# A change to a kernel

A Trainium2 kernel in raw Bass. Each change is traced through the code before it is run; then its result is given, and at the end why.

## The inputs

From the reference program:

~~~python
D_MODEL = 1024
BATCH = 1
SEQ = 256
DEPTH = 1
DEC_BATCH = 1
DEC_SEQ = 64
PAST_LEN = 512
CHUNK = 64
N_META = 16
Q_BLOCK = 128
M_HEADS = 4
M_DK = D_MODEL // M_HEADS
M_DV = D_MODEL // M_HEADS
M_QK = M_HEADS * M_DK
M_V = M_HEADS * M_DV
CONV_W = 4
A_HEADS = 8
NOPE_DIM = 128
ROPE_DIM = 64
V_HEAD = 128
Q_LORA = 3 * D_MODEL // 8
KV_LORA = D_MODEL // 4
ROPE_THETA = 10000.0
ATTN_SCALE = (NOPE_DIM + ROPE_DIM) ** -0.5
N_EXPERTS = 32
TOP_K = 4
D_FF = D_MODEL
SWIGLU_LIMIT = 7.0
SWIGLU_ALPHA = 1.702
MOE_BLOCK = 128
EPS = 1e-6
IN_SIZES = (2 * M_QK, M_V, M_V, M_HEADS, M_HEADS, Q_LORA, KV_LORA, ROPE_DIM, D_MODEL, D_MODEL)
IN_SPLITS = tuple(int(s) for s in np.cumsum(IN_SIZES)[:-1])
D_IN = int(sum(IN_SIZES))
kernel_name = 'hybrid_mlstm_mla_moe_stream_step'
~~~

The reference program's inputs, by name, type and shape:

~~~text
x_prompt: float32 [1, 256, 1024]
x_sample: float32 [1, 64, 1024]
cache_kv_latent: float32 [1, 1, 512, 256]
cache_k_rope: float32 [1, 1, 512, 64]
state_mlstm_C: float32 [1, 1, 4, 256, 256]
state_mlstm_n: float32 [1, 1, 4, 256]
state_mlstm_m: float32 [1, 1, 4]
state_conv: float32 [1, 1, 3, 2048]
meta_tokens: float32 [16, 1024]
g_mix_norm: float32 [1, 1024]
w_in: float32 [1, 1024, 6856]
b_if: float32 [1, 8]
w_conv: float32 [1, 4, 2048]
b_conv: float32 [1, 2048]
g_mh_norm: float32 [1, 1024]
w_proj_a: float32 [1, 1024, 1024]
g_q_norm: float32 [1, 384]
g_kv_norm: float32 [1, 256]
w_uq: float32 [1, 384, 1536]
w_uk: float32 [1, 256, 8, 128]
w_uv: float32 [1, 256, 8, 128]
w_proj_b: float32 [1, 1024, 1024]
w_out: float32 [1, 1024, 1024]
g_ffn_norm: float32 [1, 1024]
w_router: float32 [1, 1024, 32]
b_router: float32 [1, 32]
w_gate_up: float32 [1, 32, 1024, 2048]
b_gate_up: float32 [1, 32, 2048]
w_down: float32 [1, 32, 1024, 1024]
b_down: float32 [1, 32, 1024]
g_final_norm: float32 [1024]
~~~

## The kernel

This version passes the check below. Parts that the changes do not touch are left out, as marked.

~~~python
import concourse.bass as bass
import numpy as np
from concourse import mybir
from contextlib import ExitStack
F32 = mybir.dt.float32
I32 = mybir.dt.int32
U32 = mybir.dt.uint32
ALU = mybir.AluOpType
ACT = mybir.ActivationFunctionType
AX = mybir.AxisListType
D = 1024
KD = D // 128
TS, TM, TX = 64, 16, 256
TP = TM + TX
NT = TS + TP
PAST = 512
ROWS = [(0, 128), (128, 128), (256, NT - 256)]
CHUNKS = [(0, 64), (64, 16)] + [(80 + 64 * c, 64) for c in range(4)]
# ... lines 19 to 21 left out
NE, TOPK, BLK = 32, 4, 64
# ... lines 23 to 25 left out
EPS = 1e-6
# ... lines 27 to 36 left out
VEC = [("g_mix_norm", 8), ("b_conv", 16), ("w_conv", 64), ("g_mh_norm", 8), ("g_q_norm", 3), ("g_kv_norm", 2),
       ("state_mlstm_n", 8), ("g_ffn_norm", 8), ("state_conv", 48), ("b_i", 1), ("b_f", 1), ("state_mlstm_m", 1)]
VEC_AT = {name: sum(n for _, n in VEC[:j]) for j, (name, _) in enumerate(VEC)}
VEC_N = sum(n for _, n in VEC)
def constants():
    c = np.zeros((128, CONST_N), np.float32)
# ... lines 43 to 45 left out
    put("ident", np.eye(128))
    put("ones", np.ones((128, 128)))
    put("below", np.triu(np.ones((128, 128)), 1))
    half = ROPE // 2
    pos = np.concatenate([TM + PAST + np.arange(TS), np.arange(TP)]).astype(np.float32)
    freq = np.float32(10000.0) ** (-np.arange(half, dtype=np.float32) / np.float32(half))
    ang = (pos[None, :] * freq[:, None].astype(np.float32)).astype(np.float32)
    put("cos", np.concatenate([np.cos(ang), np.cos(ang)] * 2))
    put("sin", np.concatenate([-np.sin(ang), np.sin(ang)] * 2))
    put("swap", np.kron(np.eye(2), np.roll(np.eye(ROPE), half, axis=0)))
    mask = np.zeros((64, NT))
    for c0, n in CHUNKS:
        mask[:, c0:c0 + n] = np.where(np.arange(64)[:, None] <= np.arange(n)[None, :], 0.0, NEG)
    put("mask", np.concatenate([mask, mask]))
    put("expert", np.tile(np.arange(NE), (128, 1)))
    put("block", np.tile(np.arange(NB1), (128, 1)))
    p = np.arange(128)[:, None]
    put("lane", p % 32)
    put("slot", np.tile(np.arange(BLK), (128, 1)))
    put("thr", np.tile(np.array([-1] + [BLK * n for n in range(1, 6)]), (128, 1)))
    first = np.repeat([c0 for c0, _ in ROWS], TOPK)[None, :]
    put("tok4", TOPK * (first + p - NT))
# ... lines 68 to 74 stand in the diff
UPSLOT, DNSLOT = [4, 5, 3, 0], [1, 2]
def by_chunk(pair, h, src):
    return [(pair[:, TS * h:TS * h + TS], src[:, 0:TS]),
# ... lines 78 to 92 left out
UPD = [0, 4, 1, 5, 2, 6, 3, 7]
def at_heads(g, m):
    return slice(64 * g, 64 * g + m)
# ... lines 96 to 107 stand in the diff
            if n < 6:
                j += [("sc", hp, n, p) for p in range(2 if n == 0 else 1)]
            if n == 1 and hp:
# ... lines 111 to 146 left out
def build(nc, i, o, x_rows_dram, y_rows_dram):
    with ExitStack() as ctx:
        def sb(name, shape, dt=F32):
            return ctx.enter_context(nc.sbuf_tensor(name, shape, dt))
        def sem(name):
# ... lines 152 to 156 left out
        r_qk = sb("r_qk", [128, 16 * (NT + 3)])
# ... lines 158 to 161 left out
        vec = sb("vec", [128, VEC_N])
# ... lines 163 to 168 left out
        mst = sb("mst", [4, 16])
# ... lines 170 to 180 left out
        def r3(ap, a):
            return ap.rearrange("p (a b) -> p a b", a=a)
        ident = cst("ident")
        scratch = ring[:, 4 * SLOT:6 * SLOT]
        x_raw = r3(scratch[:, 0:KD * NT], KD)
        xg_mix = r3(scratch[:, KD * NT:2 * KD * NT], KD)
        x_sq = scratch[:, 2 * KD * NT:3 * KD * NT]
        bd_rows = r_v[0:NE, 0:1024]
        xT = r3(r_xt[:, :], KD)
        qk = r3(r_qk[:, :], 16)
        vT = r3(r_v[:, :], KD)
        oT = r3(ring[:, 3 * SLOT:3 * SLOT + KD * NT], KD)
        cq = r3(r_kv[:, 0:1008], 3)
        lat = r3(r_kv[:, 1008:1680], 2)
        krT = r_kv[0:64, 1680:2016]
        kvrow = r3(r_kv[:, 2016:3296], 4)
# ... lines 197 to 203 stand in the diff
        r_x = r_v[:, 7 * NT:8 * NT]
        rows4 = r3(r_o[0:4, :], 8)
        R_IG, R_LF, R_B, R_A, R_DN, R_WK = (rows4[:, n, :] for n in range(6))
        R_MX, R_WI = wrow[:, 0, :], wrow[:, 1, :]
# ... lines 208 to 227 left out
        ovT = r3(r_o[:, :], KD)
        mixed = r3(r_kv[:, 0:KD * NT], KD)
        x1 = r3(r_c[:, 0:3072], 3)
        x2 = r3(r_qk[:, 0:3072], 3)
        x1T = r3(r_o[:, :], KD)
        g_ffn_b = r_v[:, 1216:2240]
        g_fin_b = r_xt[:, 0:1024]
        w_rt = r3(r_xt[:, 1024:1280], KD)
# ... lines 236 to 284 left out
        def up_w(k):
            at = UPSLOT[k // 2] * SLOT + 2 * D * (k % 2)
            return ring[:, at:at + 2 * D]
        def y_turn(t, r):
            n = 3 * r + t
            at = 4 * SLOT + D * n if n < 8 else 3 * SLOT + D * (n - 8)
            return ring[0:ROWS[t][1], at:at + D]
        def dn_w(j):
            at = DNSLOT[j // 2] * SLOT + 2 * D * (j % 2)
            return ring[:, at:at + 2 * D].rearrange("p (s f) -> p s f", s=2)
        V_GMIX, V_BCONV, V_WCONV, V_GMH, V_GQ, V_GKV, V_N0, V_GFFN = (VEC_AT[n] for n in (
            "g_mix_norm", "b_conv", "w_conv", "g_mh_norm", "g_q_norm", "g_kv_norm", "state_mlstm_n", "g_ffn_norm"))
        convst = r3(vec[:, VEC_AT["state_conv"]:VEC_AT["state_conv"] + 48], 3)
        b_i, b_f, m_first = (vec[0:4, VEC_AT[n]:VEC_AT[n] + 1] for n in ("b_i", "b_f", "state_mlstm_m"))
        banks = [ctx.enter_context(nc.psum_tensor(f"bank{b}", [128, 512], F32)) for b in range(8)]
        bank_full = [sem(f"bank_full{b}") for b in range(8)]
        bank_free = [sem(f"bank_free{b}") for b in range(8)]
# ... lines 302 to 306 left out
        def taken(eng, *name):
            n = JOB[name]
            eng.wait_ge(bank_free[n % 8], n // 8 + 1)
# ... lines 310 to 317 stand in the diff
        dn_in = [sem(f"dn_in{n}") for n in range(4)]
        (cq_ready, kv_ready, kr_ready, low_v, low_s, conv_done, sig_ready, qk_ready,
         tail_done, pad_set, ones_set, n_set, lg_d, lg_a, gates_x, gates4, wprev_ready, e_ready, q_scaled, hs_v, hs_s,
         hn_ready, q_ready, pmax, pnorm, mix_a, x1_ss, x1_v, x1_s, x2_ready, chosen_set, gate_x, gate_e, moe_tab,
         stored, stored_c) = map(sem, (
             "cq_ready", "kv_ready", "kr_ready", "low_v", "low_s", "conv_done",
             "sig_ready", "qk_ready", "tail_done", "pad_set", "ones_set", "n_set", "lg_d", "lg_a", "gates_x", "gates4",
             "wprev_ready", "e_ready", "q_scaled", "hs_v", "hs_s", "hn_ready", "q_ready", "pmax", "pnorm", "mix_a",
             "x1_ss", "x1_v", "x1_s", "x2_ready", "chosen_set", "gate_x", "gate_e", "moe_tab", "stored", "stored_c"))
        m_glu, gates_set, kr_in = sem("m_glu"), sem("gates_set"), sem("kr_in")
        root_set, num_clear = sem("root_set"), sem("num_clear")
        gates_out, mx_in, emat_set, wi_in = sem("gates_out"), sem("mx_in"), sem("emat_set"), sem("wi_in")
        w_rt_set, gT_full, gT_taken = map(sem, ("w_rt_set", "gT_full", "gT_taken"))
        (m_xrow, m_gath, m_xg, m_gt, m_sig, m_hid, m_yrow, m_gate, m_up, m_down, m_store, m_dve, m_pick, m_turn, m_hidT,
         fin_v, fin_ss, fin_s, fin_out, all_out) = map(sem, (
             "m_xrow", "m_gath", "m_xg", "m_gt", "m_sig", "m_hid", "m_yrow", "m_gate", "m_up", "m_down", "m_store",
             "m_dve", "m_pick", "m_turn", "m_hidT", "fin_v", "fin_ss", "fin_s", "fin_out", "all_out"))
        m_rows_in, m_read = sem("m_rows_in"), sem("m_read")
        x_sent, yrow_free = sem("x_sent"), sem("yrow_free")
        nblkT_set, cmpT_set, gates_norm, tab_d, idx_set, table_clear, be_set, idx_now = map(sem, (
            "nblkT_set", "cmpT_set", "gates_norm", "tab_d", "idx_set", "table_clear", "be_set",
            "idx_now"))
        bd_full, bd_free, pool_goes = sem("bd_full"), sem("bd_free"), sem("pool_goes")
        fin_y = [sem(f"fin_y{n}") for n in range(12)]
        fin_sum = sem("fin_sum")
        dve_step, act_step = sem("dve_step"), sem("act_step")
        def pslot(slot, n):
            return ring[:, slot * SLOT:slot * SLOT + n]
# ... lines 346 to 352 stand in the diff
        for n in range(2):
            in_at[f"v{n}"] = (2048 + 512 * n, 512)
            in_at[f"o{n}"] = (3072 + 512 * n, 512)
# ... lines 356 to 362 stand in the diff
            elif name[:2] in sq_w:
                PV[name] = r3(pslot(p, 4096), 8)
                c = int(name[2])
                loads[name] = [(PV[name], sq_w[name[:2]][:, :, 512 * c:512 * c + 512])]
            elif name[:2] == "uq":
                PV[name] = r3(pslot(p, 3 * 768), 3)
                c = int(name[2])
                loads[name] = [(PV[name], i["w_uq"][0].rearrange("(k p) c -> p k c", p=128)[
                    :, :, 768 * c:768 * c + 768])]
            else:
                v = pslot(p, 4096)
# ... lines 374 to 382 stand in the diff
        dn = i["w_down"][0].rearrange("e (j p s) f -> p e j (s f)", p=128, s=2)
# ... lines 384 to 399 stand in the diff
            panel("ukuv")
            sp.dma_start(cache_lat, i["cache_lat_t"]).then_inc(ld_cache, 16)
            sp.dma_start(cache_kr, i["cache_kr_t"]).then_inc(ld_cache, 16)
# ... lines 403 to 405 left out
            filled(sp, "cq", 2)
            panel("qk0")
# ... lines 408 to 410 left out
            filled(sp, "ckv", 1)
            panel("qk1")
            filled(sp, "qk", 3)
            panel("qk2")
            filled(sp, "qr", 1)
            panel("uq1")
            filled(sp, "qk", 7)
            panel("qk3")
# ... lines 419 to 450 left out
            sp.dma_start(g_ffn_b, i["g_ffn_norm"].broadcast_to([128, D])).then_inc(ld_late, 16)
# ... lines 452 to 485 left out
            for r in range(4):
# ... lines 487 to 490 left out
                for t, (c0, m) in enumerate(ROWS):
                    sp.dma_start(y_turn(t, r), y_rows_dram[8 * c0:8 * c0 + 8 * m, :].rearrange("(t h) d -> t (h d)", h=8)[
                        :, 1024 * r:1024 * r + 1024]).then_inc(fin_y[3 * r + t], 16)
            for t in range(3):
# ... lines 495 to 498 left out
                elif t == 1:
# ... lines 500 to 504 left out
        def _(pe):
            def begin(*name):
                n = JOB[name]
                if n >= 8:
                    pe.wait_ge(bank_free[n % 8], n // 8)
                return banks[n % 8]
            def end(ins, *name):
                ins.then_inc(bank_full[JOB[name] % 8], 1)
            def group(out, pairs, **kw):
                for n, (l, r) in enumerate(pairs):
                    ins = pe.matmul(out, l, r, start=(n == 0), stop=(n == len(pairs) - 1), **kw)
                return ins
            def turn(out, src):
                return pe.transpose(out, src, ident[0:src.shape[0], 0:src.shape[0]])
            def warm(b, n):
                for _ in range(n):
                    pe.matmul(b[:, 0:128], ident, ident, start=True, stop=True, skip_group_check=True)
            def project(name, panel, at, m, src=xT, kk=KD):
# ... lines 523 to 529 stand in the diff
                    pe.wait_ge(ld_first[k // 2], 32)
# ... lines 531 to 552 stand in the diff
            for name, lo, hi in (("ssq", 0, 3), ("ssk", 3, 5)):
                pe.wait_ge(cq_ready, hi)
                b = begin(name)
                end(group(b[:, 0:NT], [(cst("ones"), sq[:, k, :]) for k in range(lo, hi)]), name)
            pe.wait_ge(kr_in, 1)
            b = begin("krs")
            end(group(b[0:64, 0:NT], [(cst("swap", 64)[:, 0:64], kr_raw)]), "krs")
            def fill(name):
# ... lines 561 to 566 left out
                project(name, panel, 128 * (n % 4), 128, {"ya": oT, "yb": ovT}.get(kind, xT))
            pe.wait_ge(xt_ready, KD)
            fill(("qk", 0))
            def keys_turned():
                pe.wait_ge(kv_ready, 2)
                pe.wait_ge(kr_ready, 1)
                for t, (c0, m) in enumerate(KEYS):
                    b = begin("kvrow", t)
# ... lines 575 to 580 stand in the diff
                    for q, row in enumerate((R_A, R_DN, R_WK)):
                        at = 12 * c + 4 * q
                        ins = turn(b[0:m, at:at + 4], row[:, c0:c0 + m])
                end(ins, "cols")
            def values_out(hp):
                for c in range(6):
                    taken(pe, "ol", hp, c)
                for h in (0, 1):
                    b = begin("ov", hp, h)
                    at = 128 * (2 * hp + h)
                    end(group(b[:, 0:NT], [(PV["uv"][:, r, at:at + 128], olat[:, r, h, :]) for r in (0, 1)]),
                        "ov", hp, h)
            def keys_back(c):
                c0, m = CHUNKS[c]
                q0 = qcol(c0)
                for s in range(2):
                    b = begin("krow", c, s)
                    for k in range(4):
                        ins = turn(b[0:m, 128 * k:128 * k + 128], qk[:, 8 + 4 * s + k, q0:q0 + m])
                    end(ins, "krow", c, s)
            def values_back(c):
                c0, m = CHUNKS[c]
                q0 = qcol(c0)
                for s in range(2):
                    b = begin("vrow", c, s)
                    for k in range(4):
                        ins = turn(b[0:m, 128 * k:128 * k + 128], vT[:, 4 * s + k, c0:c0 + m])
                    end(ins, "vrow", c, s)
                b = begin("s", c)
                for p in range(2):
                    for j in range(2):
                        for g in range(2):
                            h = p + 2 * g
                            ins = pe.matmul(b[at_heads(g, m), 64 * p:64 * p + m], qk[:, 8 + 2 * h + j, q0:q0 + m],
                                            qk[:, 2 * h + j, q0:q0 + m], start=(j == 0), stop=(j == 1),
                                            skip_group_check=True)
                end(ins, "s", c)
            panel_here(pe, "ukuv")
            for hp in range(4):
                w = f"uq{hp // 2}"
                panel_here(pe, w)
                for h in (0, 1):
                    at = 192 * (2 * (hp % 2) + h)
                    project(("qn", hp, h), w, at, 128, cq, 3)
                b = begin("qr", hp)
                for k in range(3):
                    for h in (0, 1):
                        at = 192 * (2 * (hp % 2) + h) + 128
                        ins = pe.matmul(b[64 * h:64 * h + 64, 0:NT], PV[w][:, k, at:at + 64], cq[:, k, :], start=(k == 0),
                                        stop=(k == 2), skip_group_check=True)
# ... lines 631 to 636 stand in the diff
                end(group(b[:, 0:NT], [(cst("swap"), qx)]), "qrs", hp)
                for h in (0, 1):
                    taken(pe, "qn", hp, h)
                for n in range(4):
                    h, r = n // 2, n % 2
                    b = begin("ql", hp, n)
                    end(group(b[:, 0:NT], [(PV["uk"][:, 2 * hp + h, 128 * r:128 * r + 128], qn[:, h, :])]), "ql", hp, n)
# ... lines 644 to 647 left out
                if hp == 0:
                    pe.wait_ge(ld_cache, 48)
                    for t in range(4):
                        taken(pe, "kvrow", t)
                def scores(hp, c):
                    c0, m = CHUNKS[c]
# ... lines 654 to 657 left out
                    for p, (kl, k0, n, kr_) in enumerate(parts):
                        b = begin("sc", hp, c, p)
                        end(group(b[0:2 * m, 0:n], [(ql_[r], kl[:, r, k0:k0 + n]) for r in (0, 1)]
                                  + [(qr_, kr_[:, k0:k0 + n])]), "sc", hp, c, p)
                def key_tiles(c):
                    if c == 0:
                        return [(0, k, 128, cache_row[:, k, :]) for k in range(4)] + [(1, 4, TS, kvrow[:, 3, :])]
                    n = sum(CHUNKS[c]) - TS
                    return [(0, k, min(128, n - 128 * k), kvrow[:, k, :]) for k in range((n + 127) // 128)]
# ... lines 667 to 814 left out
            def count(t):
                n = ROWS[t][1]
                pe.wait_ge(chosen_set, t + 1)
                pe.matmul(pos[:, NE * t:NE * t + NE], cst("below")[0:n, :], chosen[0:n, t, :], start=(t == 0), stop=True,
                          skip_group_check=True)
                ins = pe.matmul(pos[:, NE * (t + 1):4 * NE].rearrange("p (a e) -> p a e", e=NE), cst("ones")[0:n, :],
                                chosen[0:n, t:t + 1, :].broadcast_to([n, 3 - t, NE]), start=(t == 0), stop=(t == 2),
                                skip_group_check=True)
# ... lines 823 to 839 left out
            for n, (l, r) in enumerate(pairs):
                for half_ in range(2):
                    ins = pe.matmul(b[BLK * half_:BLK * half_ + BLK, 0:NB1], l, r, start=(n == 0), stop=(n == len(pairs) - 1),
                                    skip_group_check=True)
# ... lines 844 to 954 left out
        def _(act):
            steps = [0]
            def step(ins):
                steps[0] += 1
                ins.then_inc(act_step, 1)
                act.wait_ge(act_step, steps[0])
            def take(ins, *name):
                n = JOB[name]
                ins.then_inc(bank_free[n % 8], 1)
                act.wait_ge(bank_free[n % 8], n // 8 + 1)
            def signal(ins, s, v):
                ins.then_inc(s, 1)
                act.wait_ge(s, v)
            def copy(out, src, scale=1.0):
                return act.activation(out, src, ACT.Copy, scale=scale)
            act.dma_start(vec[:, :], i["vecs"]).then_inc(ld_vec, 16)
# ... lines 971 to 974 left out
            for n in range(4):
                k = 2 * n + 1
                act.wait_ge(ld_first[n], 32)
# ... lines 978 to 991 stand in the diff
            signal(act.activation(R_MX, R_MX, ACT.Ln), lg_a, 2)
            for n in range(2):
                filled(act, "ckv", n)
# ... lines 995 to 1004 stand in the diff
            def sigmoid_qk(n):
                act.wait_ge(conv_done, n + 1)
# ... lines 1007 to 1010 left out
            def fill(name):
# ... lines 1012 to 1024 left out
                elif kind == "v":
# ... lines 1026 to 1029 left out
                elif kind == "o":
                    filled(act, *name)
                    take(act.activation(oT[:, n, :], p[:, 0:NT], ACT.Sigmoid), *name)
                elif kind == "g":
# ... lines 1034 to 1043 left out
            def keys_out(c):
                c0, m = CHUNKS[c]
# ... lines 1046 to 1051 left out
            for hp in range(4):
                if hp == 0:
                    for t, (c0, m) in enumerate(KEYS):
# ... lines 1055 to 1060 stand in the diff
                        if j < 2:
                            step(copy(dst, src))
                        else:
                            take(copy(dst, src), "ql", hp, n)
                fill(mla_fill(hp, "ql"))
                for c in range(8):
                    if c < 6:
                        u, m = 6 * hp + c, CHUNKS[c][1]
# ... lines 1069 to 1071 left out
                        parts = [(0, PAST), (PAST, TS)] if c == 0 else [(0, CHUNKS[c][0] + m - TS)]
                        for p, (at, n) in enumerate(parts):
                            take(act.activation(prob[u % 3][0:2 * m, at:at + n], bank(("sc", hp, c, p))[0:2 * m, 0:n],
                                                ACT.Exp, bias=st[0:2 * m, u % 3, 3:4], scale=SCALE,
# ... lines 1076 to 1078 left out
                    if c >= 2:
                        u, (c0, m) = 6 * hp + c - 2, CHUNKS[c - 2]
# ... lines 1081 to 1192 left out
            with act.Fori(0, nb) as b:
                act.wait_ge(m_gt, b + 1)
                act.activation(sg, gt, ACT.Sigmoid, scale=ALPHA).then_inc(m_sig, 1)
# ... lines 1196 to 1221 left out
        def _(dve):
            steps = [0]
            def step(ins):
                steps[0] += 1
                ins.then_inc(dve_step, 1)
                dve.wait_ge(dve_step, steps[0])
            def take(ins, *name):
                n = JOB[name]
                ins.then_inc(bank_free[n % 8], 1)
                dve.wait_ge(bank_free[n % 8], n // 8 + 1)
            def signal(ins, s, v):
                ins.then_inc(s, 1)
                dve.wait_ge(s, v)
            def ts(out, a, s1, op0, s2=None, op1=ALU.bypass):
                return dve.tensor_scalar(out, a, s1, s2, op0, op1)
            def tt(out, a, b, op):
                return dve.tensor_tensor(out, a, b, op)
            def stt(out, a, s, b, op0, op1):
                return dve.scalar_tensor_tensor(out=out, in0=a, scalar=s, in1=b, op0=op0, op1=op1)
            signal(dve.memset(ss[:, 15:16], 1.0), root_set, 1)
            dve.wait_ge(ld_vec, 16)
            for n in range(4):
                k = 2 * n
                dve.wait_ge(ld_first[n], 32)
                signal(ts(xg_mix[:, k, :], x_raw[:, k, :], vec[:, V_GMIX + k:V_GMIX + k + 1], ALU.mult), xg_even, n + 1)
            dve.wait_ge(sq_odd, 4)
            step(tt(x_sq[:, 0:4 * NT], x_sq[:, 0:4 * NT], x_sq[:, 4 * NT:8 * NT], ALU.add))
# ... lines 1249 to 1271 stand in the diff
            dve.wait_ge(lg_a, 1)
# ... lines 1273 to 1290 stand in the diff
                take(ins, name)
                signal(ts(ss[:, 15:16], r[:, 0:1], 1.0, ALU.mult), low_v, n + 1)
            filled(dve, "krs")
            take(tt(kr_tmp, bank(("krs",))[0:64, 0:NT], cst("sin", 64), ALU.mult), "krs")
# ... lines 1295 to 1297 left out
            step(dve.reciprocal(rk, rk))
            for n in range(2):
                signal(stt(lat[:, n, :], lat[:, n, :], vec[:, V_GKV + n:V_GKV + n + 1], rk, ALU.mult, ALU.mult),
# ... lines 1301 to 1306 stand in the diff
                def cols(c, g):
                    m, at, heads = CHUNKS[c][1], 12 * c, slice(0, 4) if g == 0 else slice(2, 4)
                    dst = colT[at_heads(g, m), c, :, 0:heads.stop - heads.start]
                    return dve.tensor_copy(dst, p[0:m, at:at + 12].rearrange("p (a b) -> p a b", a=3)[:, :, heads])
                for c in range(6):
                    step(cols(c, 0))
                    if c < 5:
                        step(cols(c, 1))
                take(cols(5, 1), "cols")
            def conv_silu(n):
                taken(dve, "qk", n)
                u = u_pad[:, n % 2, :]
                def w(j):
                    return vec[:, V_WCONV + 16 * j + n:V_WCONV + 16 * j + n + 1]
                step(ts(qk[:, n, :], u[:, 0:339], w(0), ALU.mult, vec[:, V_BCONV + n:V_BCONV + n + 1], ALU.add))
                for j in (1, 2):
                    step(stt(qk[:, n, :], u[:, j:j + 339], w(j), qk[:, n, :], ALU.mult, ALU.add))
                signal(stt(qk[:, n, :], u[:, 3:342], w(3), qk[:, n, :], ALU.mult, ALU.add), conv_done, n + 1)
                dve.wait_ge(sig_ready, n + 1)
                signal(stt(qk[:, n, :], qk[:, n, :], 1.0 if n < 8 else 1.0 / 16, sig[:, n % 2, :],
                           ALU.mult, ALU.mult), qk_ready, n + 1)
            def fill(name):
# ... lines 1329 to 1333 left out
                elif kind == "v" and n == 0:
                    conv_silu(15)
                elif kind == "o":
                    taken(dve, "o", n)
                    step(ts(oT[:, n, :], oT[:, n, :], vec[:, V_GMH + n:V_GMH + n + 1], ALU.mult))
                elif kind == "yb":
# ... lines 1340 to 1344 left out
                elif kind == "ya":
# ... lines 1346 to 1349 left out
            for hp in range(4):
                if hp == 1:
                    dve.wait_ge(mx_in, 32)
                    for p in range(2):
                        signal(stt(emat[:, p, :], emat[:, p, :], -1.0, cst("mask"), ALU.mult, ALU.add), emat_set, p + 1)
                for h in (0, 1):
                    filled(dve, "qn", hp, h)
# ... lines 1357 to 1363 stand in the diff
                take(tt(qtmp, bank(("qrs", hp))[:, 0:NT], cst("sin"), ALU.mult), "qrs", hp)
                step(tt(qx, qx, cst("cos"), ALU.mult))
                for h in (0, 1):
                    rows = slice(64 * h, 64 * h + 64)
                    for j, ((dst, a), (_, b)) in enumerate(zip(by_chunk(qr, h, qx[rows, :]),
# ... lines 1369 to 1375 left out
                for c in range(9):
                    if c < 6:
                        u, m = 6 * hp + c, CHUNKS[c][1]
                        s = st[0:2 * m, u % 3, :]
                        parts = [PAST, TS] if c == 0 else [CHUNKS[c][0] + m - TS]
                        for p, n in enumerate(parts):
# ... lines 1382 to 1385 left out
                        signal(ts(s[:, 3:4], s[:, 0:1], -SCALE, ALU.mult), pmax, u + 1)
                    if 1 <= c <= 6:
                        u, (c0, m) = 6 * hp + c - 1, CHUNKS[c - 1]
# ... lines 1389 to 1611 left out
            with dve.Fori(0, nb) as b:
                dve.wait_ge(m_gate, b + 1)
                ts(gt, banks[2][:, :], LIMIT, ALU.min).then_inc(m_gt, 1)
                ts(pick, lane, be[:, bass.ds(dve.snap(b + 1), 1)], ALU.is_equal).then_inc(m_pick, 1)
                dve.wait_ge(m_up, 8 * b + 8)
                ts(up, banks[3][:, :], LIMIT, ALU.min, -LIMIT, ALU.max).then_inc(m_read, 1)
# ... lines 1618 to 1622 left out
                stt(hid, up, 1.0, gt, ALU.add, ALU.mult).then_inc(m_hid, 1)
# ... lines 1624 to 1627 left out
            def add_turn(t, r):
                m = ROWS[t][1]
                dve.wait_ge(fin_y[3 * r + t], 16)
                ins = stt(x1[0:m, t, :], y_turn(t, r), gate_by[0:m, t, r:r + 1], x1[0:m, t, :], ALU.mult, ALU.add)
# ... lines 1632 to 1635 left out
            def fin_mean(t):
# ... lines 1637 to 1639 left out
                signal(ts(r, r, 1.0 / D, ALU.mult, EPS, ALU.add), fin_v, t + 1)
            def fin_scale(t):
# ... lines 1642 to 1645 left out
                signal(stt(x1[0:m, t, :], x1[0:m, t, :], r, g_fin_b[0:m, :], ALU.mult, ALU.mult), fin_out, t + 1)
# ... lines 1647 to 1655 left out
            fin_scale(1)
            fin_mean(2)
            fin_scale(2)
# ... lines 1659 to 1664 stand in the diff
            pool.dma_start(y_rows_dram[0:8, 0:NT].rearrange("(q h) t -> h q t", q=2), wrow[:, :, :]).then_inc(gates_out, 16)
            pool.wait_ge(gates_out, 16)
            for g in range(2):
# ... lines 1668 to 1670 left out
            for t, (c0, m) in enumerate(KEYS):
                taken(pool, "kvrow", t)
                if t < 3:
                    store(o["p_lat"][0, 0, c0 - TS:c0 - TS + m, :], kvrow[0:m, t, 0:256], stored_kv)
                    store(o["p_kr"][0, 0, c0 - TS:c0 - TS + m, :], kvrow[0:m, t, 256:320], stored_kv)
                else:
                    store(o["s_lat"][0, 0], kvrow[0:m, t, 0:256], stored_kv)
                    store(o["s_kr"][0, 0], kvrow[0:m, t, 256:320], stored_kv)
# ... lines 1679 to 1699 left out
            pool.wait_ge(gates_x, 1)
# ... lines 1701 to 1750 left out
INS = ["x_prompt", "x_sample", "cache_kv_latent", "state_mlstm_C", "meta_tokens", "w_in", "w_proj_a", "w_uq", "w_uv",
       "w_proj_b", "w_out", "g_ffn_norm", "w_router", "b_router",
       "w_gate_up", "b_gate_up", "w_down", "b_down", "g_final_norm"]
OUTS = [("y_p", (1, TX, D)), ("y_s", (1, TS, D)), ("p_lat", (1, 1, TP, KVL)), ("p_kr", (1, 1, TP, ROPE)),
# ... lines 1755 to 1757 left out
def laid_out(inputs):
    def tiles(a):
        return np.ascontiguousarray(a.reshape(-1, 128, a.shape[-1]).transpose(1, 0, 2))
    vecs = np.zeros((128, VEC_N), np.float32)
    for name, n in VEC:
        if n > 1:
            vecs[:, VEC_AT[name]:VEC_AT[name] + n] = np.asarray(inputs[name]).reshape(n, 128).T
# ... lines 1765 to 1775 stand in the diff
def kernel(**inputs):
    import concourse.bacc as bacc
    from concourse.bass_utils import run_bass_kernel_spmd as run
    nc = bacc.Bacc("TRN2", target_bir_lowering=False, num_devices=1)
    arrays, i, o = {}, {}, {}
    for name in INS:
        arrays["in_" + name] = np.ascontiguousarray(inputs[name])
    arrays["in_consts"] = constants()
    for name, a in laid_out({n: np.asarray(a) for n, a in inputs.items()}).items():
# ... lines 1785 to 1789 left out
    x_rows_dram = nc.dram_tensor("x_rows", (NT, D), F32).ap()
    y_rows_dram = nc.dram_tensor("y_rows", (8 * NT + 2, D // 2), F32).ap()
# ... lines 1792 to 1794 left out
~~~

## The check

Each version is built for the chip and then run in the instruction-level simulator with its race detector on. The run must end, and the outputs must be finite and agree with the reference within bounds. A version can fail by a data race, a semaphore race, a deadlock, NaN or inf, wrong values, a read of memory that it has not written, or a refusal by the build. The simulator fills memory that was never written with NaN and refuses most reads of bytes that still belong to an earlier tile.

## Change 1, to the kernel above

~~~diff
--- before.py
+++ after.py
@@ -68,7 +68,7 @@
     put("pad", np.concatenate([TOPK * NT + p % BLK, 2 * (TOPK * NT + p % BLK) + p // BLK,
                                np.where(p % BLK, 2 * NT, NT - 1)], axis=1))
     return c
-PANELS = [("ifq", 0), ("kv", 1), ("uq0", 2), ("ukuv", 3), ("qk0", 0), ("qk1", 1), ("qk2", 0), ("uq1", 2), ("qk3", 1),
+PANELS = [("low", 0), ("kv", 1), ("uq0", 2), ("ukuv", 3), ("qk0", 0), ("qk1", 1), ("qk2", 0), ("uq1", 2), ("qk3", 1),
           ("v0", 0), ("v1", 1), ("g2", 2), ("o0", 0), ("o1", 1), ("pb0", 0), ("g3", 1), ("pb1", 2), ("g0", 0), ("pa0", 1),
           ("g1", 2), ("pa1", 0), ("wo0", 1), ("wo1", 2)]
 SLOT = 4096
@@ -96,12 +96,14 @@
 def both_heads(m):
     return [slice(0, 128)] if m == 64 else [at_heads(0, m), at_heads(1, m)]
 def job_list():
-    j = [("cq", n) for n in range(3)] + [("ssx",), ("igfr",), ("ckv", 0), ("ckv", 1)] + [("ssq",), ("ssk",), ("krs",)]
+    j = [("igfr",), ("cq", 0), ("cq", 1), ("ssx",), ("cq", 2), ("ckv", 0), ("ckv", 1), ("ssq",), ("ssk",), ("krs",)]
     j += [("qk", 0)]
     for hp in range(4):
         j += [("qn", hp, h) for h in (0, 1)] + [("qr", hp)]
         if hp == 0:
-            j += [("kvrow", t) for t in range(4)] + [("cols",)]
+            j += [("kvrow", t) for t in range(4)]
+        if hp == 1:
+            j += [("cols",)]
         j += [mla_fill(hp, "q")] + [("qrs", hp)] + [("ql", hp, i) for i in range(4)]
         j += [mla_fill(hp, "ql")]
         for n in range(9):
@@ -197,7 +199,6 @@
         rq = r_kv[:, 3296:3632]
         rk = r_kv[:, 3632:3968]
         sq = r3(r_v[:, 0:5 * NT], 5)
-        w_if = r3(r_qk[:, 4880:4880 + 512], KD)
         kr_raw = r_v[0:64, 5 * NT:6 * NT]
         kr_tmp = r_v[0:64, 6 * NT:7 * NT]
         eps_x = r_v[:, 6 * NT:7 * NT]
@@ -310,8 +311,8 @@
         ld_const, ld_vec, ld_mem, ld_late, ld_ident, ld_bgu = map(sem, (
             "ld_const", "ld_vec", "ld_mem", "ld_late", "ld_ident", "ld_bgu"))
         ld_first = [sem(f"ld_first{n}") for n in range(4)]
-        ld_w_if, xg_even, xg_odd, sq_odd, sq_sum, x_var, x_root, xt_ready = map(sem, (
-            "ld_w_if", "xg_even", "xg_odd", "sq_odd", "sq_sum", "x_var", "x_root", "xt_ready"))
+        ld_w_q, xg_even, xg_odd, sq_odd, sq_sum, x_var, x_root, xt_ready = map(sem, (
+            "ld_w_q", "xg_even", "xg_odd", "sq_odd", "sq_sum", "x_var", "x_root", "xt_ready"))
         ld_cache, ld_x1, ld_C, stored_kv = sem("ld_cache"), sem("ld_x1"), sem("ld_C"), sem("stored_kv")
         slot_in = [sem(f"slot_in{n}") for n in range(4)]
         up_in = [sem(f"up_in{n}") for n in range(8)]
@@ -346,7 +347,7 @@
         w_in = i["w_in"][0].rearrange("(k p) c -> p k c", p=128)
         sq_w = {n: i[w][0].rearrange("(k p) c -> p k c", p=128)
                 for n, w in (("pa", "w_proj_a"), ("pb", "w_proj_b"), ("wo", "w_out"))}
-        in_at = {"ifq": (4104, 384), "kv": (4488, 320)}
+        in_at = {"kv": (4488, 256)}
         for n in range(4):
             in_at[f"qk{n}"] = (512 * n, 512)
             in_at[f"g{n}"] = (4808 + 512 * n, 512)
@@ -356,7 +357,10 @@
         PV, loads, need = {}, {}, {}
         slot_sum = [0] * 4
         for name, p in PANELS:
-            if name in in_at:
+            if name == "low":
+                w_first, w_q = r3(pslot(p, 2048), KD), pslot(p, 4096)[:, 2048:4096].rearrange("p (n k c) -> p n k c", n=2, k=KD)
+                loads[name] = []
+            elif name in in_at:
                 at, n = in_at[name]
                 PV[name] = r3(pslot(p, 8 * n), 8)
                 loads[name] = [(PV[name], w_in[:, :, at:at + n])]
@@ -374,9 +378,8 @@
                 PV["uk"], PV["uv"] = r3(v[:, 0:2048], 8), r3(v[:, 2048:4096], 2)
                 loads[name] = [(PV["uk"], i["w_uk_t"]),
                                (PV["uv"], i["w_uv"][0].rearrange("(k p) h n -> p k (h n)", p=128))]
-            if name != "ifq":
-                slot_sum[p] += 16 * len(loads[name])
-                need[name] = slot_sum[p]
+            slot_sum[p] += 16 * len(loads[name])
+            need[name] = slot_sum[p]
         def panel_here(eng, name):
             eng.wait_ge(slot_in[dict(PANELS)[name]], need[name])
         gu = i["w_gate_up"][0].rearrange("e (k p) f -> p e k f", p=128)
@@ -384,16 +387,15 @@
         block = ctx.enter_context(nc.Block())
         @block.sync
         def _(sp):
-            w_q, (q_at, q_n) = PV["ifq"], in_at["ifq"]
             for n in range(4):
                 ks = slice(2 * n, 2 * n + 2)
                 sp.dma_start(x_raw[:, ks, :], i["x_t"][:, ks, :]).then_inc(ld_first[n], 16)
-                sp.dma_start(w_q[:, ks, :], w_in[:, ks, q_at:q_at + q_n]).then_inc(ld_first[n], 16)
+                sp.dma_start(w_first[:, ks, :], i["w_first"][:, ks, :]).then_inc(ld_first[n], 16)
             def panel(name):
                 slot = dict(PANELS)[name]
                 for dst, src in loads[name]:
                     sp.dma_start(dst, src).then_inc(slot_in[slot], 16)
-            sp.dma_start(w_if, i["w_if"]).then_inc(ld_w_if, 16)
+            sp.dma_start(w_q, i["w_q"]).then_inc(ld_w_q, 16)
             panel("kv")
             sp.dma_start(const[:, 256:CONST_N], i["consts"][:, 256:CONST_N]).then_inc(ld_const, 16)
             panel("uq0")
@@ -523,7 +525,7 @@
                 b = begin(*name)
                 end(group(b[0:m, 0:NT], [(PV[panel][:, k, at:at + m], src[:, k, :]) for k in range(kk)]), *name)
             pe.wait_ge(ld_ident, 16)
-            low = [begin("cq", n) for n in range(3)]
+            low = [begin("igfr"), begin("cq", 0)]
             warm(low[0], 12)
             for k in range(KD):
                 if k % 2 == 0:
@@ -531,22 +533,21 @@
                     pe.wait_ge(xg_even, k // 2 + 1)
                 else:
                     pe.wait_ge(xg_odd, k // 2 + 1)
-                for n in range(3):
-                    ins = pe.matmul(low[n][:, 0:NT], PV["ifq"][:, k, 128 * n:128 * n + 128], xg_mix[:, k, :],
+                for n in range(2):
+                    ins = pe.matmul(low[n][:, 0:NT], w_first[:, k, 128 * n:128 * n + 128], xg_mix[:, k, :],
                                     start=(k == 0), stop=(k == KD - 1), skip_group_check=True)
                     if k == KD - 1:
-                        end(ins, "cq", n)
+                        end(ins, *(("igfr",), ("cq", 0))[n])
+            def query_low(n):
+                b = begin("cq", n)
+                end(group(b[:, 0:NT], [(w_q[:, n - 1, k, :], xg_mix[:, k, :]) for k in range(KD)]), "cq", n)
+            pe.wait_ge(ld_w_q, 16)
+            query_low(1)
             pe.wait_ge(sq_sum, 1)
             b = begin("ssx")
             end(group(b[:, 0:NT], [(cst("ones"), x_sq[:, NT * k:NT * k + NT]) for k in range(2)]), "ssx")
+            query_low(2)
             panel_here(pe, "kv")
-            pe.wait_ge(ld_w_if, 16)
-            b = begin("igfr")
-            for k in range(KD):
-                for row, w in ((0, w_if[:, k, :]), (64, PV["kv"][:, k, 256:320])):
-                    ins = pe.matmul(b[row:row + 64, 0:NT], w, xg_mix[:, k, :], start=(k == 0), stop=(k == KD - 1),
-                                    skip_group_check=True)
-            end(ins, "igfr")
             for n in range(2):
                 project(("ckv", n), "kv", 128 * n, 128, xg_mix)
             pe.wait_ge(ld_const, 16)
@@ -575,6 +576,7 @@
                     turn(b[0:m, 0:128], lat[:, 0, c0:c0 + m])
                     turn(b[0:m, 128:256], lat[:, 1, c0:c0 + m])
                     end(turn(b[0:m, 256:320], krT[:, c0:c0 + m]), "kvrow", t)
+            def gates_columns():
                 pe.wait_ge(gates4, 1)
                 b = begin("cols")
                 for c, (c0, m) in enumerate(CHUNKS):
@@ -631,6 +633,8 @@
                 end(ins, "qr", hp)
                 if hp == 0:
                     keys_turned()
+                if hp == 1:
+                    gates_columns()
                 fill(mla_fill(hp, "q"))
                 taken(pe, "qr", hp)
                 b = begin("qrs", hp)
@@ -978,14 +982,15 @@
                 signal(copy(xg_mix[:, k, :], x_raw[:, k, :], vec[:, V_GMIX + k:V_GMIX + k + 1]), xg_odd, n + 1)
                 signal(act.activation(x_sq[:, 2 * NT * n:2 * NT * n + 2 * NT],
                                       x_raw[:, 2 * n:2 * n + 2, :].rearrange("p k t -> p (k t)"), ACT.Square), sq_odd, n + 1)
-            def queries_low():
-                for n in range(3):
+            def queries_low(first, stop):
+                for n in range(first, stop):
                     filled(act, "cq", n)
                     signal(act.activation(sq[:, n, :], bank(("cq", n))[:, 0:NT], ACT.Square), cq_ready, n + 1)
                     take(copy(cq[:, n, :], bank(("cq", n))[:, 0:NT], vec[:, V_GQ + n:V_GQ + n + 1]), "cq", n)
-            queries_low()
+            queries_low(0, 2)
             act.wait_ge(x_var, 1)
             signal(act.activation(r_x, r_x, ACT.Sqrt), x_root, 1)
+            queries_low(2, 3)
             act.wait_ge(lg_d, 1)
             signal(act.activation(R_MX, R_A, ACT.Exp), lg_a, 1)
             act.wait_ge(lg_d, 2)
@@ -995,10 +1000,6 @@
                 signal(act.activation(sq[:, 3 + n, :], bank(("ckv", n))[:, 0:NT], ACT.Square), cq_ready, n + 4)
             for n in range(2):
                 take(copy(lat[:, n, :], bank(("ckv", n))[:, 0:NT]), "ckv", n)
-            act.wait_ge(gates_x, 1)
-            step(act.activation(R_WI, R_WI, ACT.Exp, scale=-1.0))
-            step(act.activation(R_DN, R_DN, ACT.Exp, scale=-1.0))
-            signal(act.activation(R_WK, R_WK, ACT.Exp), gates4, 1)
             act.wait_ge(low_v, 2)
             for n, r in enumerate((rk, rq)):
                 signal(act.activation(r, r, ACT.Sqrt), low_s, n + 1)
@@ -1055,6 +1056,11 @@
                         filled(act, "kvrow", t)
                         take(copy(kvrow[0:m, t, :], bank(("kvrow", t))[0:m, 0:320]), "kvrow", t)
                 fill(mla_fill(hp, "q"))
+                if hp == 0:
+                    act.wait_ge(gates_x, 1)
+                    step(act.activation(R_WI, R_WI, ACT.Exp, scale=-1.0))
+                    step(act.activation(R_DN, R_DN, ACT.Exp, scale=-1.0))
+                    signal(act.activation(R_WK, R_WK, ACT.Exp), gates4, 1)
                 for n in range(4):
                     filled(act, "ql", hp, n)
                     for j, (dst, src) in enumerate(by_chunk(qlat[:, n % 2, :], n // 2, bank(("ql", hp, n))[:, 0:NT])):
@@ -1249,23 +1255,17 @@
             signal(tt(x_sq[:, 0:2 * NT], x_sq[:, 0:2 * NT], x_sq[:, 2 * NT:4 * NT], ALU.add), sq_sum, 1)
             filled(dve, "ssx")
             p = bank(("ssx",))[:, 0:NT]
-            step(ts(eps_x, p, EPS / D, ALU.mult, EPS * EPS, ALU.add))
-            take(ts(r_x, p, 1.0 / D, ALU.mult, EPS, ALU.add), "ssx")
+            step(ts(r_x, p, 1.0 / D, ALU.mult, EPS, ALU.add))
             signal(dve.reciprocal(r_x, r_x), x_var, 1)
+            take(ts(eps_x, p, EPS / D, ALU.mult, EPS * EPS, ALU.add), "ssx")
             dve.wait_ge(x_root, 1)
-            for k in range(KD):
-                signal(stt(xT[:, k, :], x_raw[:, k, :], vec[:, V_GMIX + k:V_GMIX + k + 1], r_x, ALU.mult, ALU.mult),
-                       xt_ready, k + 1)
-            dve.wait_ge(ld_const, 16)
-            step(dve.memset(mst[:, 1:2], 0.0))
-            step(dve.tensor_copy(mst[:, 0:1], m_first))
             filled(dve, "igfr")
             p = bank(("igfr",))
             signal(tt(kr_raw, p[64:128, 0:NT], r_x[64:128, :], ALU.mult), kr_in, 1)
-            step(tt(R_IG, p[0:4, 0:NT], r_x[0:4, :], ALU.mult))
-            take(tt(R_LF, p[32:36, 0:NT], r_x[32:36, :], ALU.mult), "igfr")
+            step(tt(R_LF, p[32:36, 0:NT], r_x[32:36, :], ALU.mult))
+            take(tt(R_IG, p[0:4, 0:NT], r_x[0:4, :], ALU.mult), "igfr")
+            step(ts(R_LF, R_LF, b_f, ALU.add))
             step(ts(R_IG, R_IG, b_i, ALU.add))
-            step(ts(R_LF, R_LF, b_f, ALU.add))
             step(ts(R_B, R_LF, 0.0, ALU.min))
             step(ts(R_A, R_LF, 0.0, ALU.max))
             signal(tt(R_A, R_B, R_A, ALU.subtract), lg_d, 1)
@@ -1273,18 +1273,11 @@
             signal(ts(R_MX, R_MX, 1.0, ALU.add), lg_d, 2)
             dve.wait_ge(lg_a, 2)
             step(tt(R_LF, R_B, R_MX, ALU.subtract))
+            dve.wait_ge(ld_const, 16)
             for c0, m in CHUNKS:
                 s = slice(c0, c0 + m)
                 step(dve.tensor_tensor_scan(R_B[:, s], cst("ones", 4)[:, 0:m], R_LF[:, s], 0.0, ALU.mult, ALU.add))
             step(tt(R_A, R_IG, R_B, ALU.subtract))
-            for c, (c0, m) in enumerate(CHUNKS):
-                s, e = slice(c0, c0 + m), slice(c0 + m - 1, c0 + m)
-                step(dve.tensor_tensor_scan(R_MX[:, s], R_A[:, s], R_A[:, s], mst[:, c:c + 1], ALU.max, ALU.max))
-                new = 8 if c == 0 else c + 1
-                step(tt(mst[:, new:new + 1], R_B[:, e], R_MX[:, e], ALU.add))
-                step(ts(R_WI[:, s], R_MX[:, s], mst[:, c:c + 1], ALU.subtract))
-                step(ts(R_WK[:, s], R_A[:, s], R_MX[:, e], ALU.subtract))
-            signal(tt(R_DN, R_B, R_MX, ALU.add), gates_x, 1)
             for n, (name, r, w) in enumerate((("ssq", rq, QL), ("ssk", rk, KVL))):
                 filled(dve, name)
                 ins = stt(r, bank((name,))[:, 0:NT], 1.0 / w, eps_x, ALU.mult, ALU.add)
@@ -1301,6 +1294,16 @@
                        kv_ready, n + 1)
             dve.wait_ge(low_s, 2)
             step(dve.reciprocal(rq, rq))
+            step(dve.memset(mst[:, 1:2], 0.0))
+            step(dve.tensor_copy(mst[:, 0:1], m_first))
+            for c, (c0, m) in enumerate(CHUNKS):
+                s, e = slice(c0, c0 + m), slice(c0 + m - 1, c0 + m)
+                step(dve.tensor_tensor_scan(R_MX[:, s], R_A[:, s], R_A[:, s], mst[:, c:c + 1], ALU.max, ALU.max))
+                new = 8 if c == 0 else c + 1
+                step(tt(mst[:, new:new + 1], R_B[:, e], R_MX[:, e], ALU.add))
+                step(ts(R_WI[:, s], R_MX[:, s], mst[:, c:c + 1], ALU.subtract))
+                step(ts(R_WK[:, s], R_A[:, s], R_MX[:, e], ALU.subtract))
+            signal(tt(R_DN, R_B, R_MX, ALU.add), gates_x, 1)
             def cols_out():
                 filled(dve, "cols")
                 p = bank(("cols",))
@@ -1357,7 +1360,7 @@
                     take(tt(qn[:, h, :], bank(("qn", hp, h))[:, 0:NT], rq, ALU.mult), "qn", hp, h)
                 filled(dve, "qr", hp)
                 take(tt(qx, bank(("qr", hp))[:, 0:NT], rq, ALU.mult), "qr", hp)
-                if hp == 0:
+                if hp == 1:
                     cols_out()
                 fill(mla_fill(hp, "q"))
                 filled(dve, "qrs", hp)
@@ -1659,6 +1662,11 @@
         @block.gpsimd
         def _(pool):
             pool.memset(u_pad[:, :, 67:70], 0.0).then_inc(pad_set, 1)
+            pool.wait_ge(xg_even, 4)
+            pool.wait_ge(xg_odd, 4)
+            pool.wait_ge(x_root, 1)
+            for k in range(KD):
+                pool.tensor_tensor(xT[:, k, :], xg_mix[:, k, :], r_x, ALU.mult).then_inc(xt_ready, 1)
             def store(dst, src, s=stored):
                 pool.dma_start(dst, src).then_inc(s, 16)
             pool.wait_ge(gates4, 1)
@@ -1765,11 +1773,15 @@
     for name, a in (("b_i", inputs["b_if"][0, :4]), ("b_f", inputs["b_if"][0, 4:]),
                     ("state_mlstm_m", inputs["state_mlstm_m"][0, 0])):
         vecs[0:4, VEC_AT[name]] = a
-    w_if = np.zeros((D, 64), np.float32)
-    w_if[:, 0:4] = inputs["w_in"][0, :, 4096:4100]
-    w_if[:, 32:36] = inputs["w_in"][0, :, 4100:4104]
+    w_in = inputs["w_in"][0]
+    w_first = np.zeros((D, 256), np.float32)
+    w_first[:, 0:4] = w_in[:, 4096:4100]
+    w_first[:, 32:36] = w_in[:, 4100:4104]
+    w_first[:, 64:128] = w_in[:, 4744:4808]
+    w_first[:, 128:256] = w_in[:, 4104:4232]
+    w_q = w_in[:, 4232:4488].reshape(KD, 128, 2, 128).transpose(1, 2, 0, 3)
     x = np.concatenate([inputs["x_sample"][0], inputs["meta_tokens"], inputs["x_prompt"][0]])
-    return {"x_t": tiles(x.T), "vecs": vecs, "w_if": tiles(w_if),
+    return {"x_t": tiles(x.T), "vecs": vecs, "w_first": tiles(w_first), "w_q": np.ascontiguousarray(w_q),
             "cache_lat_t": tiles(np.asarray(inputs["cache_kv_latent"])[0, 0].T),
             "cache_kr_t": np.ascontiguousarray(np.asarray(inputs["cache_k_rope"])[0, 0].T),
             "w_uk_t": np.ascontiguousarray(np.asarray(inputs["w_uk"])[0].transpose(2, 1, 0))}
~~~

### Trace

1. Hunks in order.
- PANELS: `ifq` becomes `low`, slot 0.
- job_list: `igfr` goes first and `cq` is interleaved with `ssx`; `cols` moves from hp 0 to hp 1.
- `w_if` in `r_qk` is removed; `ld_w_if` becomes `ld_w_q`.
- `in_at["kv"]` shrinks to 256 columns. `low` defines `w_first` and `w_q` with no loads, and the slot sums lose their exception.
- SP loads `w_first` and `w_q`.
- PE: two open groups, then `query_low(1)`, `ssx`, `query_low(2)`; `igfr` leaves its old place; `gates_columns` splits off and runs at hp 1.
- ACT: `queries_low` is split; the three gate Exps move into hp 0.
- DVE: `ssx` ops are reordered, the xT loop is removed, the `ld_const` wait moves, the gate scans move after `rq`, and `cols_out` moves to hp 1.
- Pool: eight multiplies make xT.
- Host: `w_first` and `w_q` replace `w_if`.

2. Layouts. `w_first` is 8 x 256 = 2048 columns of slot 0 and `w_q` takes 2048:4096, 2 x 8 x 128. The host reshape gives (k, p, n, c), and the transpose gives (p, n, k, c), matching `w_q[:, n - 1, k, :]`. Source columns: cq0 is 4104:4232, cq1 and cq2 are 4232:4488. The rope key is 4744:4808, which is 4488 + 256, placed at 64:128. Gates sit at 0:4 and 32:36. DVE reads `p[64:128]`, `p[32:36]` and `p[0:4]`, so every row matches.

3. Weight arrival. Is anything read before it lands? `ld_first[k // 2]` at 32 needs both its DMAs, x and `w_first`. `pe.wait_ge(ld_w_q, 16)` precedes cq1. For kv, need is 16 on slot 1. `low` adds 0, so `qk0` needs 16 on slot 0, as its single load gives.

4. Slot 0 reuse. `qk0` overwrites all 4096 columns after `filled(sp, "cq", 2)`. PE order is the loop, cq1, ssx, cq2, and matmuls complete in program order by the Trainium skill's TensorE page. The bank_full increment on cq2's last matmul therefore covers every read of `w_first` and `w_q`. Slot 1 is refilled after ckv 1, still its last reader.

5. Banks. igfr 0, cq0 1, cq1 2, ssx 3, cq2 4, ckv 5 and 6, ssq 7, ssk job 8 in bank 0, krs 9 in bank 1, qk0 10 in bank 2. qn are 11 and 12, qr 13, kvrow 14 to 17, the fill 18, qrs 19, ql 20 to 23. The PE emits exactly this order. `warm(low[0], 12)` writes bank 0 before igfr's start at k = 0, on the same engine. At hp 1, `gates_columns` follows qr and precedes the fill, as in the list.

6. Does bank 0 lock up? ssk waits for igfr to be taken. DVE takes igfr after `x_root`. ACT gives `x_root` after cq0 and cq1 and `x_var`; `x_var` needs ssx. PE reaches ssx after cq1, with no bank wait below job 8. ACT then handles cq2, and PE reaches that without DVE. The lg_d and lg_a exchange alternates 1, 1, 2, 2 in both programs. The cycle is absent.

7. ssx reorder. `r_x` is written with a step, its reciprocal signals `x_var`, and DVE then writes `eps_x` while ACT takes the root of `r_x`. These are columns 6NT:7NT against 7NT:8NT, disjoint. Only DVE reads bank 3. `eps_x` is complete before ssq because take waits on its own increment.

8. New xT on Pool. Operands are SBUF fp32 and the engine is legal for `tensor_tensor`. `xg_mix` even slices come from DVE (`xg_even` 4), odd from ACT (`xg_odd` 4), and `r_x` after Sqrt (`x_root` 1). Product: (x times g) times r, the old formula. Each instruction reads bytes written by other engines under those waits and nothing written by Pool, so the Q7 core skew is harmless. Eight increments by one engine meet `pe.wait_ge(xt_ready, KD)` only when all are in.

9. Can someone overwrite `xg_mix` or `r_x` while Pool reads? Pool ends before PE issues qk0. DVE before that point writes kr_raw (5NT:6NT), kr_tmp (6NT:7NT), krT, lat, rq and gate rows, none in 7NT:8NT or the scratch ring. ACT writes sq (0:5NT), cq and lat. The `v` results that land in `r_v` follow PE fills, hence xt_ready 8. The SP cache loads have no wait in front of them in the printed run, just as before, when x_raw also lived in scratch; their addresses are left out. Later scratch users at lines 208 to 227 are left out, but results of qk0 and later inherit the xt_ready wait.

10. DVE gates. b_i, b_f and m_first have `ld_vec`. The scan reads `cst("ones", 4)`, the part behind PE's `ld_ident` wait, reached through filled ssx; `ld_const` is waited too, before the scan and before sin. Chunk 0 uses mst 0 and writes 8; chunk 1 uses mst 1 (memset) and writes 2; chunk 5 uses 5 and writes 6. `memset` and the copy step before the scans. R_MX and R_A were last used by ACT before lg_a 2.

11. Deadlock through the later gates? ACT in hp 0 waits gates_x after kvrow and the fill. DVE signals gates_x before its hp loop, needing only low_s 2, which ACT gives before its own loop. ACT's kvrow wait needs kv_ready and kr_ready; kv_ready is signalled earlier by DVE, kr_ready stands near left-out lines 1295 to 1297. PE hp 0 no longer asks for gates4. Pool's gates4 wait follows its xT work, so qk0 does not hang on it. DVE at hp 1 waits mx_in 32, fed after gates_out, which gates4 from hp 0 allows.

12. Row lifetime. `gates_columns` now reads R_A, R_DN and R_WK in `r_o` at hp 1. `ovT` is also `r_o`: ov for head pair 0 writes its first two rows, R_IG and R_LF, and its matmuls need all six `ol` banks taken. The list places something under `if n == 1 and hp:`, behind cols in hp 1; PE order then puts the transposes ahead. Safe even for later pairs.

13. colT is now written after `emat_set` in DVE order. Could a reader lean on `emat_set` alone? The reader's lines are left out. In hp 1 ACT's score exponentials wait for the pmax chain, which DVE raises after `cols_out`, so a reader in or after that loop is ordered. No printed line reads colT earlier.

14. Weighing. No printed line yields a fault. The riskiest new access is Pool's read of `xg_mix` and `r_x` beside later reuse; `pe.wait_ge(xt_ready, KD)` before qk0 closes it. The residual risk is the hidden colT reader. The forecast is a pass.

Verdict before the run: it passes the check (chance of passing: 82 in 100).

### Result

The version passed the check. It also gave the right result on a Trainium2 chip.

## Why change 1 passed

A near version deadlocked:

~~~text
DeadlockException: Deadlock detected!
simulate(): machine quiescent with 11 timeline(s) still parked — deadlock:
  Core 0: DVE waits for ACT, ACT waits for DVE.
  The program has branches, so an instruction said to be still to come may never run.
  Core 0: DVE is stuck at I-3840 (Reciprocal, kernel.py:1290): low_s (Sem158) is 0 and must be >= 1. ACT I-2725 (Activation, kernel.py:1009) would add 1, but comes 5 instructions after I-2718, where ACT is stuck; 1 more instruction would add to it.
[cut]
~~~

From that version to this one:

~~~diff
--- before.py
+++ after.py
@@ -1001,8 +1001,4 @@
             for n in range(2):
                 take(copy(lat[:, n, :], bank(("ckv", n))[:, 0:NT]), "ckv", n)
-            act.wait_ge(gates_x, 1)
-            step(act.activation(R_WI, R_WI, ACT.Exp, scale=-1.0))
-            step(act.activation(R_DN, R_DN, ACT.Exp, scale=-1.0))
-            signal(act.activation(R_WK, R_WK, ACT.Exp), gates4, 1)
             act.wait_ge(low_v, 2)
             for n, r in enumerate((rk, rq)):
@@ -1061,4 +1057,9 @@
                         take(copy(kvrow[0:m, t, :], bank(("kvrow", t))[0:m, 0:320]), "kvrow", t)
                 fill(mla_fill(hp, "q"))
+                if hp == 0:
+                    act.wait_ge(gates_x, 1)
+                    step(act.activation(R_WI, R_WI, ACT.Exp, scale=-1.0))
+                    step(act.activation(R_DN, R_DN, ACT.Exp, scale=-1.0))
+                    signal(act.activation(R_WK, R_WK, ACT.Exp), gates4, 1)
                 for n in range(4):
                     filled(act, "ql", hp, n)
~~~

The code sets the rule: a wait must not stand, in engine order, before the signal that its own producer needs. The change moves the chunk scans on DVE, and with them `signal(tt(R_DN, R_B, R_MX, ALU.add), gates_x, 1)`, below `dve.wait_ge(low_s, 2)`. DVE therefore cannot raise `gates_x` until ACT has issued both Sqrts on `rk` and `rq`.

The near version kept `act.wait_ge(gates_x, 1)` and its three Exps above `act.wait_ge(low_v, 2)` and those Sqrts. Its message shows DVE stuck at the Reciprocal on `low_s`, 0 and needing 1. The ACT instruction that would add 1 comes 5 after I-2718, where ACT is stuck. The message's visible part does not name ACT's semaphore; by the code it is likely `gates_x`.

The passing version puts that wait under `if hp == 0:`, after `fill(mla_fill(hp, "q"))`. ACT thus gives `low_s` first, DVE runs the scans and raises `gates_x`, then ACT raises `gates4`. Moving `gates_columns()` and `cols_out()` to `hp == 1` keeps the later `gates4` off the first pair on PE and DVE.

The trace in hindsight. The forecast was right. Step 11 decided it: DVE needs "only low_s 2, which ACT gives before its own loop", exactly the order whose reversal deadlocked the near version. One clause of step 6 is too strong: PE does not reach cq2 "without DVE", since `pe.wait_ge(sq_sum, 1)` and the `xg_even` waits stand before `query_low(2)`; DVE gives both before it waits for `x_root`, so there is still no cycle. The job numbers of step 5 recount correctly: ssq is 7, ssk 8 in bank 0, qk0 10 in bank 2, kvrow 14 to 17, ql 20 to 23. Step 13's pmax order and colT reader, step 12's list entry under `if n == 1 and hp:`, step 11's place for kr_ready, step 9's scratch users and cache addresses, and step 10's place of `ones` in the constants rested on left-out lines. The pass settles the colT doubt for the simulator, and the correct chip result agrees.

To carry over. When a producer's signal moves below a wait on another engine, check that this engine's own wait for the signal now stands after the instructions that release the producer. Walk both engines' programs in order through each such pair of semaphores.
